# A change to a kernel

A Trainium2 kernel in Tile. Each change is traced through the code before it is run; then its result is given, and at the end why.

## The inputs

From the reference program:

~~~python
D_MODEL = 1024
BATCH = 1
SEQ = 1024
DEPTH = 1
MLA_HEADS = 8
Q_LORA = 256
KV_LORA = 128
QK_NOPE = 64
QK_ROPE = 32
V_HEAD = 64
QK_HEAD = QK_NOPE + QK_ROPE
ROPE_THETA = 10000.0
Q_BLOCK = 128
M_HEADS = 4
M_HEAD = 128
M_WIDTH = M_HEADS * M_HEAD
CONV_K = 5
CHUNK = 128
FFN_DIM = 2816
EPS = 1e-6
IN_SPLITS = (Q_LORA, KV_LORA, QK_ROPE, M_WIDTH, M_WIDTH, 4 * M_HEADS, D_MODEL, D_MODEL)
IN_DIM = Q_LORA + KV_LORA + QK_ROPE + 2 * M_WIDTH + 4 * M_HEADS + 2 * D_MODEL
kernel_name = "hybrid_mla_mlstm_macaron_block"
~~~

The reference program's inputs, by name, type and shape:

~~~text
x: float32 [1, 1024, 1024]
positions: int32 [1, 1024]
ffn1_norm_w: float32 [1, 1024]
ffn1_w_gate: float32 [1, 1024, 2816]
ffn1_w_up: float32 [1, 1024, 2816]
ffn1_w_down: float32 [1, 2816, 1024]
mix_norm_w: float32 [1, 1024]
w_in: float32 [1, 1024, 3504]
q_a_norm_w: float32 [1, 256]
w_uq: float32 [1, 256, 768]
kv_a_norm_w: float32 [1, 128]
w_uk: float32 [1, 128, 512]
w_uv: float32 [1, 128, 512]
q_norm_w: float32 [1, 96]
k_norm_w: float32 [1, 96]
w_branch_a: float32 [1, 512, 1024]
conv_w: float32 [1, 5, 512]
conv_b: float32 [1, 512]
w_mq: float32 [1, 4, 128, 128]
w_mk: float32 [1, 4, 128, 128]
w_mv: float32 [1, 4, 128, 128]
b_igate: float32 [1, 8]
b_fgate: float32 [1, 8]
m_norm_w: float32 [1, 512]
m_skip: float32 [1, 512]
w_branch_b: float32 [1, 512, 1024]
w_out: float32 [1, 1024, 1024]
ffn2_norm_w: float32 [1, 1024]
ffn2_w_gate: float32 [1, 1024, 2816]
ffn2_w_up: float32 [1, 1024, 2816]
ffn2_w_down: float32 [1, 2816, 1024]
final_norm_w: float32 [1, 1024]
~~~

## The kernel

This version passes the check below. Parts that the changes do not touch are left out, as marked.

~~~python
import math
from functools import partial
from contextlib import ExitStack
import concourse.bass as bass
import concourse.tile as tile
from concourse import mybir
from concourse.masks import make_identity
from concourse._compat import with_exitstack
F32 = mybir.dt.float32
F32R = mybir.dt.float32r
I32 = mybir.dt.int32
AF = mybir.ActivationFunctionType
ALU = mybir.AluOpType
AX = mybir.AxisListType
PSUM = bass.MemoryType.PSUM
DRAM = bass.MemoryType.DRAM
P = 128
S = 1024
D = 1024
NT = S // P
KT = D // P
FF = 2816
NF = FF // P
EPS = 1e-6
H = 8
DH = 96
MH = 4
NSM = 432
O_M = 416
O_O = 928
O_G = 1440
O_GA = 1456
O_GB = 2480
BIG = 1e30
PI = math.pi
TWO_PI = 2 * math.pi
PI_SAFE = 3.1415925
# ... lines 38 to 40 left out
def f32(ap):
    return ap.bitcast(F32)
@with_exitstack
def block_kernel(ctx, tc, a, out):
    nc = tc.nc
    const = ctx.enter_context(tc.tile_pool(name="const", bufs=1))
    rawp = ctx.enter_context(tc.tile_pool(name="raw", bufs=2))
    nscr = ctx.enter_context(tc.tile_pool(name="nscr", bufs=2))
    small = ctx.enter_context(tc.tile_pool(name="small", bufs=3))
    spool = partial(tc.tile_pool, reuse_waits="tile")
    dram = ctx.enter_context(tc.tile_pool(name="dram", bufs=1, space=DRAM))
    big = ctx.enter_context(tc.tile_pool(name="big", bufs=1))
    ident = const.tile([P, P], F32, name="ident")
    make_identity(nc, ident)
    mhalf = const.tile([P, 32], F32, name="mhalf")
    nc.gpsimd.memset(mhalf, -0.5)
    x = []
    def x_tiles(st, side):
        xp = st.enter_context(spool(name="xpool", bufs=1, side=side))
        x[:] = [xp.tile([P, D], F32, name=f"x{t}") for t in range(NT)]
    x_d = dram.tile([S, D], F32, name="x_d")
    qk_d = dram.tile([S, 2 * H * DH], F32, name="qk_d")
    v_d = dram.tile([S, 512], F32, name="v_d")
    ga_d = dram.tile([D, S], F32, name="ga_d")
    gb_d = dram.tile([D, S], F32, name="gb_d")
    bm_d = dram.tile([512, S], F32, name="bm_d")
    mw_d = dram.tile([2, 64, P], F32, name="mw_d")
    def mm3(ps, wH, wL, mH, mL, start, stop):
        nc.tensor.matmul(ps, wH, mH, start=start, stop=False)
        nc.tensor.matmul(ps, wH, mL, start=False, stop=False)
        nc.tensor.matmul(ps, wL, mH, start=False, stop=stop)
    def row_bc(dst, src):
        n = src.shape[0]
        nc.sync.dma_start(out=dst, in_=src.rearrange("(o n) -> o n", o=1).broadcast_to([P, n]))
    def rstd_of(ms, n):
        rs = small.tile([P, n], F32, name="rs", tag=f"rs{n}")
        nc.gpsimd.tensor_tensor(out=rs, in0=ms, in1=mhalf[:, :n], op=ALU.pow)
        return rs
    def mean_eps(ss, n, inv):
        ms = small.tile([P, n], F32, name="ms", tag=f"ms{n}")
        nc.vector.tensor_scalar(out=ms, in0=ss, scalar1=inv, scalar2=EPS, op0=ALU.mult, op1=ALU.add)
        return ms
    def raw_tile():
        return rawp.tile([P, D], F32, name="raw", tag="raw")
    def rms_x(t, w_bc, xn, pool=False):
        ss = small.tile([P, 1], F32, name="ss", tag="ss")
        nc.scalar.activation(out=xn, in_=x[t], func=AF.Square, accum_out=ss)
        rs = rstd_of(mean_eps(ss, 1, 1.0 / D), 1)
        if pool:
            nc.gpsimd.tensor_scalar(out=xn, in0=x[t], scalar1=rs, scalar2=1.0, op0=ALU.mult, op1=ALU.mult)
            nc.gpsimd.tensor_tensor(out=xn, in0=xn, in1=w_bc, op=ALU.mult)
        else:
            nc.vector.scalar_tensor_tensor(out=xn, in0=x[t], scalar=rs, in1=w_bc, op0=ALU.mult, op1=ALU.mult)
        return xn
    def big_tiles(names):
        return [big.tile([P, KT, 512], F32R, name=n, tag=f"big{i}") for i, n in enumerate(names)]
    def norm_weight(src):
        w = big.tile([P, D], F32, name="nw", tag="nw")
        row_bc(w, src)
        return w
    def to_features(t, xn, XH, XL):
        c = slice((t % 4) * P, (t % 4 + 1) * P)
        for k in range(0, KT, 4):
            ps = psA.tile([P, 4, P], F32, name="psT", tag="a")
            for i in range(4):
                nc.tensor.transpose(ps[:, i, :], xn[:, (k + i) * P:(k + i + 1) * P], ident)
            h = XH[t // 4][:, k:k + 4, c]
            nc.scalar.activation(out=h, in_=ps, func=AF.Copy)
            nc.vector.tensor_tensor(out=XL[t // 4][:, k:k + 4, c], in0=ps, in1=f32(h), op=ALU.subtract)
    def xn_tile(pools, t):
        if t % 4 < 2:
            return nscr.tile([P, D], F32, name="xn", tag="xn")
        return f32(pools[2].tile([P, D], F32R, name="xn", tag=("hH", "hL")[t % 2]))
    def norm_steps(pools, weight, names):
        st = {"xn": {}}
        def step(t, skew=2):
            if t == 0:
                st["w"] = norm_weight(weight)
                st["X"] = big_tiles(names)
            if t < NT:
                st["xn"][t] = rms_x(t, st["w"], xn_tile(pools, t), t in (1, 3, 5))
            if t >= skew:
                to_features(t - skew, st["xn"].pop(t - skew), st["X"][0::2], st["X"][1::2])
            return st["X"]
        return step, st
    last_load = [None]
    def split(H_, L_, src, raw):
        last_load[0] = nc.sync.dma_start(out=raw, in_=src).ins
        nc.scalar.activation(out=H_, in_=raw, func=AF.Copy)
        nc.gpsimd.tensor_tensor(out=L_, in0=raw, in1=f32(H_), op=ALU.subtract)
    def load_cols(pool, src, nk, tag):
        raw = raw_tile()[:, :nk * P].rearrange("p (k f) -> p k f", k=nk)
        H_ = pool.tile([P, KT, P], F32R, name=tag + "H", tag=tag + "H")[:, :nk, :]
        L_ = pool.tile([P, KT, P], F32R, name=tag + "L", tag=tag + "L")[:, :nk, :]
        split(H_, L_, src.rearrange("(k p) f -> p k f", p=P), raw)
        return H_, L_
    def load_rows(pool, src, tag):
        raw = raw_tile()
        H_ = pool.tile([P, D], F32R, name=tag + "H", tag=tag + "H")
        L_ = pool.tile([P, D], F32R, name=tag + "L", tag=tag + "L")
        split(H_, L_, src, raw)
        return H_, L_
    def blocks(nf, produce, scale, after_tile, before_last=None):
        def down(chunks, last):
            n = len(chunks)
            for t in range(NT):
                po = psB.tile([P, D], F32, name="po", tag="b")
                ts_ = slice(t * P, (t + 1) * P)
                for dh in range(2):
                    ds_ = slice(dh * 512, (dh + 1) * 512)
                    for i, (hH, hL, dH, dL) in enumerate(chunks):
                        mm3(po[:, ds_], hH[:, ts_], hL[:, ts_], dH[:, ds_], dL[:, ds_], i == 0, i == n - 1)
                nc.vector.scalar_tensor_tensor(out=x[t], in0=po, scalar=scale, in1=x[t], op0=ALU.mult, op1=ALU.add)
                if last:
                    after_tile(t)
# ... lines 156 to 166 left out
    def split_h(hp, parts):
        hH = hp.tile([P, S], F32R, name="hH", tag="hH")
        hL = hp.tile([P, S], F32R, name="hL", tag="hL")
        for hf in range(2):
            hs = slice(hf * 512, (hf + 1) * 512)
            u = parts(hf)
            nc.scalar.activation(out=hH[:, hs], in_=u, func=AF.Copy)
            nc.vector.tensor_tensor(out=hL[:, hs], in0=u, in1=f32(hH[:, hs]), op=ALU.subtract)
        return hH, hL
    def ffn(wg, wu, wd, XH, XL, pools, after_tile, before_last=None, hooks={}, first=None):
        wgup, wdp, hp, tmp = pools
        def produce(f):
            if (f, 0) in hooks:
                hooks[f, 0]()
            fs = slice(f * P, (f + 1) * P)
            if f == 0 and first:
                (gH, gL), (uH, uL) = first
            else:
                gH, gL = load_cols(wgup, wg[:, fs], KT, "g")
                uH, uL = load_cols(wgup, wu[:, fs], KT, "u")
            dH, dL = load_rows(wdp, wd[fs, :], "d")
            def part(hf):
                if hf and (f, 1) in hooks:
                    hooks[f, 1]()
                pg = psA.tile([P, 512], F32, name="pg", tag="a")
                pu = psA.tile([P, 512], F32, name="pu", tag="a")
                for pp, wH, wL in ((pg, gH, gL), (pu, uH, uL)):
                    for k in range(KT):
                        mm3(pp, wH[:, k, :], wL[:, k, :], XH[hf][:, k, :], XL[hf][:, k, :], k == 0, k == KT - 1)
                s = tmp.tile([P, 512], F32, name="s", tag="s")
                nc.scalar.activation(out=s, in_=pg, func=AF.Silu)
                nc.vector.tensor_tensor(out=s, in0=pu, in1=s, op=ALU.mult)
                return s
            hH, hL = split_h(hp, part)
            return hH, hL, dH, dL
        blocks(NF, produce, 0.5, after_tile, before_last)
    def ffn_pools(st, st2, side="left"):
        wgup = st.enter_context(spool(name="wgu", bufs=2, side=side))
        hp = st.enter_context(spool(name="hp", bufs=3))
        wdp = st2.enter_context(spool(name="wdp", bufs=3))
        return wgup, wdp, hp, st2.enter_context(spool(name="ftmp", bufs=2))
    cs = const.tile([P, 2, NT, 16], F32, name="cs")
    wcn = const.tile([P, 384], F32, name="wcn")
    wqk = const.tile([P, 2, DH], F32, name="wqk")
    gbias = const.tile([P, 2, 8], F32, name="gbias")
    mcol = const.tile([P, 8, MH], F32, name="mcol")
    gt = const.tile([P, 2, 8, 8], F32, name="gt")
    def constants():
        R = raw_tile()
        def part(o, shape):
            n = math.prod(shape)
            v = R[:, o:o + n]
            return v.rearrange("p (a b c) -> p a b c", a=shape[0], b=shape[1]) if len(shape) == 3 else \
                v.rearrange("p (a b) -> p a b", a=shape[0]) if len(shape) == 2 else v
# ... lines 221 to 255 left out
    psA = psum.enter_context(spool(name="psA", bufs=4, space=PSUM))
    psB = psum.enter_context(spool(name="psB", bufs=2, space=PSUM))
    ffn1 = ctx.enter_context(ExitStack())
    ffn1b = ctx.enter_context(ExitStack())
    pools = ffn_pools(ffn1, ffn1b)
    with ExitStack() as st:
        x_tiles(st, "right")
        X1 = big_tiles(["XH0", "XL0", "XH1", "XL1"])
        fw1 = a["ffn1_w_gate"][0], a["ffn1_w_up"][0], a["ffn1_w_down"][0]
        first = []
        for t in range(NT):
# ... lines 267 to 269 left out
            if t in (1, 3):
                first.append(load_cols(pools[0], fw1[t // 2][:, 0:P], KT, "gu"[t // 2]))
        xn1 = {}
        def norm1(t):
            xn1[t] = rms_x(t, w1, xn_tile(pools, t), t in ())
        def turn1(t):
            to_features(t, xn1.pop(t), X1[0::2], X1[1::2])
        for t in range(4):
            norm1(t)
            turn1(t)
        for t in range(4, NT):
            norm1(t)
        step1, mid = norm_steps(pools, a["mix_norm_w"][0], ["HH0", "HL0", "HH1", "HL1"])
        w_in = a["w_in"][0]
        wsm = []
        def load_small():
            for k in range(0, KT, 2):
                tag = "gu"[k // 2 % 2]
                raw = raw_tile()[:, :2 * NSM].rearrange("p (k f) -> p k f", k=2)
                rows = w_in[k * P:(k + 2) * P, :].rearrange("(k p) f -> p k f", p=P)
                nc.sync.dma_start(out=raw[:, :, 0:O_M], in_=rows[:, :, 0:O_M])
                nc.sync.dma_start(out=raw[:, :, O_M:NSM], in_=rows[:, :, O_G:O_G + 16])
                wH, wL = [pools[0].tile([P, 2, NSM], F32R, name="ws" + n, tag=tag + n) for n in "HL"]
                nc.scalar.activation(out=wH, in_=raw, func=AF.Copy)
                nc.gpsimd.tensor_tensor(out=wL, in0=raw, in1=f32(wH), op=ALU.subtract)
                wsm.append((wH, wL))
        def start_mix(t):
            nc.sync.dma_start(out=x_d[t * P:(t + 1) * P, :], in_=x[t])
            step1(t)
        ffn(*fw1, X1[0::2], X1[1::2], pools, start_mix, load_small,
            {(0, 1): lambda: [turn1(t) for t in range(4, NT)], (3, 0): constants}, first)
    HH, HL = mid["X"][0::2], mid["X"][1::2]
    def in_cols(wcol, o, evac, between=None):
        wH, wL = load_cols(wcol, w_in[:, o:o + P], KT, "d")
        for hf in range(2):
            if hf and between is not None:
                between()
            ps = psA.tile([P, 512], F32, name="pin", tag="a")
            for k in range(KT):
                mm3(ps, wH[:, k, :], wL[:, k, :], HH[hf][:, k, :], HL[hf][:, k, :], k == 0, k == KT - 1)
            evac(hf, ps)
    def gate_cols(wcol, gst, o, dst, f, between=None):
        def evac(hf, ps):
            g = gst.tile([P, 512], F32, name="gst", tag="s")
            nc.scalar.activation(out=g, in_=ps, func=AF.Copy)
            nc.scalar.dma_start(out=dst[f * P:(f + 1) * P, hf * 512:(hf + 1) * 512], in_=g)
        in_cols(wcol, o + f * P, evac, between)
    ffn1b.close()
    right = ctx.enter_context(ExitStack())
    wcol = right.enter_context(spool(name="wcol", bufs=2, side="right"))
    gst = right.enter_context(spool(name="gst", bufs=2, side="right"))
    with ExitStack() as st:
# ... lines 322 to 324 left out
        def load_up():
            for k in range(2):
                w = [pools[2].tile([P, 768], F32R, name="uq" + n, tag="h" + n) for n in "HL"]
                split(*w, a["w_uq"][0, k * P:(k + 1) * P, :], raw_tile()[:, :768])
                uq.append(w)
            ukv.extend(pools[2].tile([P, 2, 512], F32R, name="ukv" + n, tag="h" + n) for n in "HL")
            raw = raw_tile().rearrange("p (i f) -> p i f", i=2)
            for i, n in enumerate(("w_uk", "w_uv")):
                nc.sync.dma_start(out=raw[:, i, :], in_=a[n][0])
            nc.scalar.activation(out=ukv[0], in_=raw, func=AF.Copy)
            nc.gpsimd.tensor_tensor(out=ukv[1], in0=raw, in1=f32(ukv[0]), op=ALU.subtract)
        def latents(t):
            hf, c = t // 4, slice((t % 4) * P, (t % 4 + 1) * P)
            ps = psA.tile([P, 512], F32, name="psm", tag="a")
            for k in range(KT):
                mm3(ps[:, :NSM], HH[hf][:, k, c], HL[hf][:, k, c], wsm[k // 2][0][:, k % 2, :], wsm[k // 2][1][:, k % 2, :], k == 0, k == KT - 1)
            csm = ft.tile([P, NSM], F32, name="csm", tag="csm")
            nc.scalar.activation(out=csm, in_=ps[:, :NSM], func=AF.Copy)
            gin = csm[:, O_M:NSM].rearrange("p (g h) -> p g h", g=2)
            nc.vector.tensor_tensor(out=gt[:, :, 0:4, t], in0=gin[:, :, 0:4], in1=gbias[:, :, 0:4], op=ALU.add)
            nc.vector.tensor_tensor(out=gt[:, :, 4:8, 7 - t], in0=gin[:, :, 4:8], in1=gbias[:, :, 4:8], op=ALU.add)
            cn = ft.tile([P, 384], F32, name="cn", tag="cn")
            ss2 = small.tile([P, 2], F32, name="ss2", tag="ss2")
            ms2 = small.tile([P, 2], F32, name="ms2", tag="ms2")
            for i, (o, n) in enumerate(((0, 256), (256, 128))):
                nc.scalar.activation(out=cn[:, o:o + n], in_=csm[:, o:o + n], func=AF.Square, accum_out=ss2[:, i:i + 1])
                nc.vector.tensor_scalar(out=ms2[:, i:i + 1], in0=ss2[:, i:i + 1], scalar1=1.0 / n, scalar2=EPS, op0=ALU.mult, op1=ALU.add)
            rs2 = rstd_of(ms2, 2)
            for i, (o, n) in enumerate(((0, 256), (256, 128))):
                nc.vector.scalar_tensor_tensor(out=cn[:, o:o + n], in0=csm[:, o:o + n], scalar=rs2[:, i:i + 1],
                                               in1=wcn[:, o:o + n], op0=ALU.mult, op1=ALU.mult)
            return csm, cn
        def turn_latents(csm, cn):
            pc = psA.tile([P, 4, P], F32, name="pc", tag="a")
            for i in range(3):
                nc.tensor.transpose(pc[:, i, :], cn[:, i * P:(i + 1) * P], ident)
            cH = ft.tile([P, 3, P], F32R, name="cH", tag="cH")
            cL = ft.tile([P, 3, P], F32R, name="cL", tag="cL")
            nc.scalar.activation(out=cH, in_=pc[:, 0:3, :], func=AF.Copy)
            nc.vector.tensor_tensor(out=cL, in0=pc[:, 0:3, :], in1=f32(cH), op=ALU.subtract)
            return csm, cH, cL
        def heads(t, csm, cH, cL):
            qk = ft.tile([P, 2 * H, DH], F32, name="qk", tag="qk")
            nc.gpsimd.tensor_copy(out=qk[:, 8:16, 64:96], in_=csm[:, 384:416].unsqueeze(1).broadcast_to([P, 8, 32]))
            pq = psB.tile([P, 2, 512], F32, name="pq", tag="b")
# ... lines 370 to 374 left out
            pkv = psB.tile([P, 2, 512], F32, name="pkv", tag="b")
# ... lines 376 to 378 left out
            vt = ft.tile([P, 512], F32, name="vt", tag="vt")
# ... lines 380 to 382 left out
        def norm_rope(t, qk):
            ssk = small.tile([P, 16], F32, name="ssk", tag="ssk")
            for i in range(2):
                s_ = ft1.tile([P, 8, DH], F32, name="sqk", tag="sqk")
# ... lines 387 to 393 left out
            for i in range(2):
                rt = ft1.tile([P, 2, 8, 2, 16], F32, name="rt", tag="rt")
# ... lines 396 to 401 left out
                nc.vector.tensor_tensor(out=qk[:, hs, 64:80], in0=tc_[:, :, 0], in1=ts_[:, :, 1], op=ALU.subtract)
                nc.vector.tensor_tensor(out=qk[:, hs, 80:96], in0=tc_[:, :, 1], in1=ts_[:, :, 0], op=ALU.add)
            nc.sync.dma_start(out=qk_d[t * P:(t + 1) * P, :], in_=qk.rearrange("p h d -> p (h d)"))
        ahead, lat = {}, {}
# ... lines 406 to 409 left out
        def turn_next(t):
            if t < NT:
                lat[t] = turn_latents(*ahead.pop(t))
# ... lines 413 to 420 left out
    with ExitStack() as st:
        m2 = st.enter_context(spool(name="ml2", bufs=2))
        m1 = st.enter_context(spool(name="ml1", bufs=1))
        gp = st.enter_context(spool(name="gate", bufs=1))
        mc = st.enter_context(spool(name="mlc", bufs=3))
        m3 = st.enter_context(spool(name="ml3", bufs=2))
        G = 64
        FW, BW = slice(0, 32), slice(32, 64)
        def gtile(name, n=P):
            return gp.tile([G, n], F32, name=name)
        def project(h, meanwhile=lambda: None):
            mi = m2.tile([P, S + 4], F32, name="mi", tag="mi")
            wm = m2.tile([P, 3, P], F32, name="wm", tag="wm")
            qT = m2.tile([P, NT, P], F32, name="qT", tag="qT")
            kT = m2.tile([P, NT, P], F32, name="kT", tag="kT")
            va = m2.tile([P, NT, P + 1], F32, name="va", tag="va")
            ot = m3.tile([P, S], F32, name="ot", tag="ot")
            xc = m3.tile([P, S], F32, name="xc", tag="xc")
            meanwhile()
            nc.gpsimd.memset(mi[:, 0:2], 0.0)
            nc.gpsimd.memset(mi[:, S + 2:S + 4], 0.0)
            in_cols(wcol, O_M + h * P, lambda hf, ps: nc.scalar.activation(
                out=mi[:, 2 + hf * 512:514 + hf * 512], in_=ps, func=AF.Copy))
            meanwhile()
            acc = nscr.tile([P, S], F32, name="acc", tag="xn")
            nc.scalar.activation(out=acc, in_=mi[:, 0:S], func=AF.Identity, scale=mcol[:, 0, h:h + 1], bias=mcol[:, 5, h:h + 1])
            for j in range(1, 5):
                nc.vector.scalar_tensor_tensor(out=acc, in0=mi[:, j:j + S], scalar=mcol[:, j, h:h + 1], in1=acc, op0=ALU.mult, op1=ALU.add)
            nc.scalar.activation(out=xc, in_=acc, func=AF.Silu)
            for i, n in enumerate(("w_mq", "w_mk", "w_mv")):
                nc.sync.dma_start(out=wm[:, i, :], in_=a[n][0, h])
            in_cols(wcol, O_O + h * P, lambda hf, ps: nc.scalar.activation(
                out=ot[:, hf * 512:(hf + 1) * 512], in_=ps, func=AF.Sigmoid))
            meanwhile()
            nc.gpsimd.memset(va[:, :, P:P + 1], 1.0)
            pv = psB.tile([P, NT, P], F32, name="pv", tag="b")
            for c in range(NT):
                nc.tensor.matmul(pv[:, c, :], mi[:, 2 + c * P:2 + (c + 1) * P], wm[:, 2, :], start=True, stop=True)
            nc.scalar.activation(out=va[:, :, 0:P], in_=pv, func=AF.Copy)
            for i, (dst, sc) in enumerate(((qT, 1.0), (kT, float(P ** -0.5)))):
                for hf in range(2):
                    ps = psA.tile([P, 512], F32, name="pqk", tag="a")
                    nc.tensor.matmul(ps, wm[:, i, :], xc[:, hf * 512:(hf + 1) * 512], start=True, stop=True)
                    nc.scalar.activation(out=dst[:, hf * 4:(hf + 1) * 4, :], in_=ps.rearrange("p (c t) -> p c t", c=4), func=AF.Copy, scale=sc)
            return xc, ot, va, qT, kT
        gate_out = []
        def gate_math():
            pg = psA.tile([G, 2, P], F32, name="pgt", tag="a")
            for i in range(2):
                nc.tensor.transpose(pg[:, i, :], gt[:, i].rearrange("p a b -> p (a b)"), ident)
            gi, lf, t1, b_, A_, z = (gtile(n) for n in ("gi", "lf", "t1", "b_", "A_", "z"))
# ... lines 472 to 477 left out
            onesg = gtile("onesg")
            nc.gpsimd.memset(onesg, 1.0)
            zerog = gtile("zerog")
            nc.gpsimd.memset(zerog, 0.0)
            nc.vector.tensor_tensor_scan(out=b_[FW], data0=onesg[FW], data1=lf[FW], initial=0.0, op0=ALU.mult, op1=ALU.add)
            nc.vector.tensor_tensor_scan(out=b_[BW, ::-1], data0=onesg[BW], data1=lf[BW, ::-1], initial=0.0, op0=ALU.mult, op1=ALU.add)
            asr = gtile("asr")
            nc.vector.tensor_tensor(out=asr, in0=gi, in1=b_, op=ALU.subtract)
            nc.vector.tensor_tensor_scan(out=A_[FW], data0=zerog[FW], data1=asr[FW], initial=-BIG, op0=ALU.add, op1=ALU.max)
            nc.vector.tensor_tensor_scan(out=A_[BW, ::-1], data0=zerog[BW], data1=asr[BW, ::-1], initial=-BIG, op0=ALU.add, op1=ALU.max)
            last = gp.tile([G, 2], F32, name="last")
# ... lines 489 to 492 left out
            pr = psA.tile([1, 2, G], F32, name="pr", tag="a")
            for i in range(2):
                nc.tensor.transpose(pr[:, i, :], last[:, i:i + 1], ident[:G, :G])
            seq = gp.tile([1, 2, 8, 9], F32, name="seq")
# ... lines 497 to 499 left out
            mall = gp.tile([1, 8, 9], F32, name="mall")
            nc.vector.tensor_tensor_scan(out=mall.rearrange("p a b -> p (a b)"), data0=seq[:, 0].rearrange("p a b -> p (a b)"),
                                         data1=seq[:, 1].rearrange("p a b -> p (a b)"), initial=0.0, op0=ALU.max, op1=ALU.add)
            rows = gp.tile([1, 3, G], F32, name="rows")
            nc.vector.tensor_copy(out=rows[:, 0].rearrange("p (a b) -> p a b", b=8), in_=mall[:, :, 0:8])
            nc.vector.tensor_tensor(out=rows[:, 1], in0=rows[:, 0], in1=pr[:, 0, :], op=ALU.max)
            nc.vector.tensor_tensor(out=rows[:, 2], in0=rows[:, 0], in1=rows[:, 1], op=ALU.subtract)
            nc.scalar.activation(out=rows[:, 2], in_=rows[:, 2], func=AF.Exp)
            one1 = gp.tile([1, P], F32, name="one1")
            nc.vector.memset(one1, 1.0)
            yield
            pd = psA.tile([P, G + 2], F32, name="pd", tag="a")
            nc.tensor.matmul(pd[:, 0:G], one1, rows[:, 2], start=True, stop=True)
            decay = gp.tile([P, G], F32, name="decay")
# ... lines 514 to 516 left out
            mcl = gp.tile([G, 2], F32, name="mcl")
            nc.vector.tensor_copy(out=mcl, in_=pd[:G, G:G + 2])
            mneg = gp.tile([G, 1], F32, name="mneg")
            nc.vector.tensor_scalar(out=mneg, in0=mcl[:, 1:2], scalar1=-1.0, scalar2=None, op0=ALU.mult)
            M_, iw, em, ws = gtile("M_"), gtile("iw"), gtile("em"), gtile("ws")
            nc.vector.tensor_scalar(out=M_, in0=A_, scalar1=mcl[:, 0:1], scalar2=None, op0=ALU.max)
            nc.scalar.activation(out=iw, in_=M_, func=AF.Exp, scale=-1.0, bias=mcl[:, 0:1])
            nc.sync.dma_start(out=mw_d[0], in_=M_)
# ... lines 525 to 529 left out
            pt = psA.tile([P, 3, G], F32, name="ptt", tag="a")
            for i, src in enumerate((asr, em, ws)):
                nc.tensor.transpose(pt[:, i, :], src, ident[:G, :G])
            gT = gp.tile([P, 3, G], F32, name="gT")
            nc.vector.tensor_copy(out=gT, in_=pt)
            gate_out.extend((decay, gT))
        def cell(h, decay, gT, xc, ot, va, qT, kT):
            pk = psB.tile([P, NT, P], F32, name="pk", tag="b")
# ... lines 538 to 540 left out
            for d in range(2):
                r0 = d * 32 + h * 8
                order = slice(None, None, -1) if d else slice(None)
                dm_ = m1.tile([P, NT, P], F32, name="dm", tag=f"dm{d}")
# ... lines 545 to 549 left out
                qi_ = m1.tile([P, NT, P], F32, name="qi", tag=f"qi{d}")
                nc.sync.dma_start(out=qi_, in_=mw_d[1:2, r0:r0 + 8, :].broadcast_to([P, NT, P]))
                nc.gpsimd.tensor_tensor(out=qi_, in0=qi_, in1=qT[:, order, :], op=ALU.mult)
                kw_ = m1.tile([P, NT, P], F32, name="kw", tag=f"kw{d}")
# ... lines 554 to 557 left out
            pS = psB.tile([P, NT, P], F32, name="pS", tag="b")
            for c in range(NT):
                nc.tensor.matmul(pS[:, c, :], kT[:, c, :], qT[:, c, :], start=True, stop=True)
            for d in range(2):
                order = slice(None, None, -1) if d else slice(None)
                nc.vector.tensor_tensor(out=dm[d], in0=pS[:, order, :], in1=dm[d], op=ALU.mult)
            num = [m3.tile([P, NT, P + 1], F32, name="num", tag="num") for d in range(2)]
            C = [None, None]
            pn = [None, None]
            for j in range(NT):
                for d in range(2):
                    r0 = d * 32 + h * 8
                    c = 7 - j if d else j
                    if j % 2 == 0:
                        pn[d] = psA.tile([P, 2, P + 1], F32, name="pn", tag="a")
                    if j < NT - 1:
                        pkv = psA.tile([P, P + 1], F32, name="pkv2", tag="a")
# ... lines 575 to 578 left out
                    if j < NT - 1:
                        Cn = mc.tile([P, P + 1], F32, name="C", tag=f"C{d}")
# ... lines 581 to 585 left out
                    if j % 2:
                        nc.scalar.activation(out=num[d][:, j - 1:j + 1, :], in_=pn[d], func=AF.Copy)
            hsum = nscr.tile([P, S], F32, name="hsum", tag="xn").rearrange("p (c t) -> p c t", c=NT)
            for d in range(2):
                r0 = d * 32 + h * 8
                dn = small.tile([P, 8], F32, name="dn", tag="dn")
# ... lines 592 to 598 left out
                else:
                    nc.vector.tensor_tensor(out=num[d][:, :, 0:P], in0=num[d][:, :, 0:P], in1=dnb, op=ALU.mult)
                    nc.gpsimd.tensor_tensor(out=hsum, in0=hsum, in1=num[d][:, ::-1, 0:P], op=ALU.add)
            sq = num[0][:, :, 0:P]
            nc.scalar.activation(out=sq, in_=hsum, func=AF.Square)
            ssm = small.tile([P, 8], F32, name="ssm", tag="ssm")
            nc.vector.tensor_reduce(out=ssm, in_=sq, axis=AX.X, op=ALU.add)
            rs = rstd_of(mean_eps(ssm, 8, 1.0 / P), 8)
            nc.gpsimd.tensor_tensor(out=hsum, in0=hsum, in1=rs.unsqueeze(2).broadcast_to([P, NT, P]), op=ALU.mult)
            ph = psB.tile([P, NT, P], F32, name="ph", tag="b")
            for c in range(NT):
                nc.tensor.transpose(ph[:, c, :], hsum[:, c, :], ident)
            nc.scalar.activation(out=xc, in_=xc, func=AF.Copy, scale=mcol[:, 7, h:h + 1])
            nc.vector.scalar_tensor_tensor(out=xc, in0=ph.rearrange("p c t -> p (c t)"), scalar=mcol[:, 6, h:h + 1], in1=xc, op0=ALU.mult, op1=ALU.add)
            nc.gpsimd.tensor_tensor(out=xc, in0=xc, in1=ot, op=ALU.mult)
            nc.gpsimd.dma_start(out=bm_d[h * P:(h + 1) * P, :], in_=xc)
        steps = gate_math()
        def step_gates():
            next(steps, None)
        nxt = project(0, step_gates)
        for h in range(MH):
# ... lines 620 to 622 left out
            cell(h, *gate_out, *cur)
            gate_cols(wcol, gst, O_GB, gb_d, 2 * h)
            if h + 1 < MH:
                gate_cols(wcol, gst, O_GB, gb_d, 2 * h + 1)
    psum.close()
    with ExitStack() as st:
        psA = psT = st.enter_context(spool(name="psT", bufs=4, space=PSUM))
        psS = st.enter_context(spool(name="psS", bufs=2, space=PSUM))
        qkp = st.enter_context(spool(name="qkp", bufs=1))
        atp = st.enter_context(spool(name="atp", bufs=2))
        pep = st.enter_context(spool(name="pep", bufs=3))
        php = st.enter_context(spool(name="php", bufs=2))
        tok, vhl, qkT = {}, {}, {}
        def load_pair(h):
            for i in range(2):
                v = qkp.tile([P, NT, 2 * DH], F32, name=f"tok{i}", tag=f"tok{i}")
                o = (i * H + h) * DH
                nc.sync.dma_start(out=v, in_=qk_d[:, o:o + 2 * DH].rearrange("(t p) d -> p t d", p=P))
                tok[h, i] = v
            vr = raw_tile()
            nc.sync.dma_start(out=vr.rearrange("p (t d) -> p t d", t=NT), in_=v_d[:, h * 64:(h + 2) * 64].rearrange("(t p) d -> p t d", p=P))
            w = qkp.tile([P, NT, 2, 2, 64], F32R, name="vhl", tag="vhl")
            vr = vr.rearrange("p (t h d) -> p t h d", t=NT, h=2)
            nc.scalar.activation(out=w[:, :, :, 0, :], in_=vr, func=AF.Copy)
            nc.gpsimd.tensor_tensor(out=w[:, :, :, 1, :], in0=vr, in1=f32(w[:, :, :, 0, :]), op=ALU.subtract)
            vhl[h] = w
        def prep(h, i):
            src = tok[h - h % 2, i]
            TH = atp.tile([DH, NT, P], F32R, name=f"TH{i}", tag=f"TH{i}")
            TL = atp.tile([DH, NT, P], F32R, name=f"TL{i}", tag=f"TL{i}")
            for t in range(0, NT, 4):
                pT = psT.tile([P, 4, P], F32, name="pT", tag="a")
                for j in range(4):
                    nc.tensor.transpose(pT[:DH, j, :], src[:, t + j, (h % 2) * DH:(h % 2 + 1) * DH], ident)
                nc.scalar.activation(out=TH[:, t:t + 4], in_=pT[:DH], func=AF.Copy)
                nc.vector.tensor_tensor(out=TL[:, t:t + 4], in0=pT[:DH], in1=f32(TH[:, t:t + 4]), op=ALU.subtract)
            qkT[h, i] = (TH, TL)
        def scores(h, t):
            qH, qL = qkT[h, 0]
            kH, kL = qkT[h, 1]
            pS = psS.tile([P, S], F32, name="pSc", tag="b")
            for hf in range(2):
                mm3(pS[:, hf * 512:(hf + 1) * 512], qH[:, t, :], qL[:, t, :],
                    kH[:, hf * 4:(hf + 1) * 4, :], kL[:, hf * 4:(hf + 1) * 4, :], True, True)
            nm = small.tile([P, 1], F32, name="nm", tag="nm")
            nc.vector.tensor_reduce(out=nm, in_=pS, axis=AX.X, op=ALU.max, negate=True)
            pe = pep.tile([P, S], F32, name="pe", tag="pe")
            sm = small.tile([P, 1], F32, name="sm", tag="sm")
            nc.scalar.activation(out=pe, in_=pS, func=AF.Exp, bias=nm, accum_out=sm)
            ri = small.tile([P, 1], F32, name="ri", tag="ri")
            nc.vector.reciprocal(out=ri, in_=sm)
            nc.gpsimd.tensor_scalar(out=pe, in0=pe, scalar1=ri, scalar2=1.0, op0=ALU.mult, op1=ALU.mult)
            return pe
        def turn(pe, PH, PL, j):
            c = slice(j * P, (j + 1) * P)
            for k in range(0, NT, 4):
                pP = psT.tile([P, 4, P], F32, name="pP", tag="a")
                for i in range(4):
                    nc.tensor.transpose(pP[:, i, :], pe[:, (k + i) * P:(k + i + 1) * P], ident)
                nc.scalar.activation(out=PH[:, k:k + 4, c], in_=pP, func=AF.Copy)
                nc.vector.tensor_tensor(out=PL[:, k:k + 4, c], in0=pP, in1=f32(PH[:, k:k + 4, c]), op=ALU.subtract)
        def weigh(h, qb, PH, PL):
            po = psT.tile([P, 256], F32, name="pav", tag="a")
# ... lines 686 to 689 left out
            lo = qkp.tile([P, 256], F32, name="lo", tag="lo")
# ... lines 691 to 699 left out
        N = H * NT
        LEAD = 2
        pes, P2, todo = {}, {}, None
        for s in range(N + LEAD + 1):
            if s < N:
                h, t = divmod(s, NT)
                pes[s] = scores(h, t)
                if s == 1:
                    gate_cols(wcol, gst, O_GB, gb_d, KT - 1)
                if s == 2:
# ... lines 710 to 715 left out
                if h + 1 < H:
                    if t == 2 and h % 2:
                        load_pair(h + 1)
                    if t == 4:
                        prep(h + 1, 0)
                    if t == 5:
                        prep(h + 1, 1)
            u = s - LEAD
            if 0 <= u < N:
                if u % 2 == 0:
                    P2 = [php.tile([P, NT, 256], F32R, name=n, tag=n) for n in ("PH", "PL")]
# ... lines 727 to 732 left out
    with ExitStack() as st:
        psA = st.enter_context(spool(name="psA4", bufs=4, space=PSUM))
        psB = st.enter_context(spool(name="psB4", bufs=2, space=PSUM))
        x_tiles(st, "left")
        pools = ffn_pools(st, st, "right")
        wgup, wdp, hp, tmp = pools
        def produce(f):
# ... lines 740 to 743 left out
            for src in (gb_d, ga_d):
                g = nscr.tile([P, S], F32, name="sg", tag="xn")
# ... lines 746 to 753 left out
            def part(hf):
                hs = slice(hf * 512, (hf + 1) * 512)
                for (wH, wL), mH, mL, g in ((Wb, bH, bL, sg[0]), (Wa, aH, aL, sg[1])):
                    p_ = psA.tile([P, 512], F32, name="pbr", tag="a")
                    for k in range(4):
                        mm3(p_, wH[:, k, :], wL[:, k, :], mH[:, k, hs], mL[:, k, hs], k == 0, k == 3)
                    nc.vector.tensor_tensor(out=g[:, hs], in0=p_, in1=g[:, hs], op=ALU.mult)
                s = tmp.tile([P, 512], F32, name="s", tag="s")
                nc.gpsimd.tensor_tensor(out=s, in0=sg[0][:, hs], in1=sg[1][:, hs], op=ALU.add)
                return s
            hH, hL = split_h(hp, part)
            return hH, hL, dH, dL
        step2, mid = norm_steps(pools, a["ffn2_norm_w"][0], ["YH0", "YL0", "YH1", "YL1"])
        blocks(KT, produce, 1.0, step2)
        def finish(t):
            if t == 0:
                mid["w"] = norm_weight(a["final_norm_w"][0])
            nc.sync.dma_start(out=out[0, t * P:(t + 1) * P, :], in_=rms_x(t, mid["w"], xn_tile(pools, t)))
        Y = mid["X"]
        ffn(a["ffn2_w_gate"][0], a["ffn2_w_up"][0], a["ffn2_w_down"][0], Y[0::2], Y[1::2], pools, finish,
            hooks={(0, 1): lambda: [step2(NT), step2(NT + 1)]})
_INS = ["x", "positions", "ffn1_norm_w", "ffn1_w_gate", "ffn1_w_up", "ffn1_w_down", "mix_norm_w", "w_in",
# ... lines 776 to 778 left out
def kernel(**inputs):
# ... lines 780 to 784 left out
    for name in _INS:
        v = np.ascontiguousarray(inputs[name])
        arrays[f"in_{name}"] = v
        args[name] = nc.dram_tensor(f"in_{name}", v.shape, mybir.dt.from_np(v.dtype), kind="ExternalInput").ap()
    out = nc.dram_tensor("out_0", (1, S, D), F32, kind="ExternalOutput").ap()
# ... lines 790 to 794 left out
~~~

## The check

Each version is built for the chip and then run in the instruction-level simulator with its race detector on. The run must end, and the outputs must be finite and agree with the reference within bounds. A version can fail by a data race, a semaphore race, a deadlock, NaN or inf, wrong values, a read of memory that it has not written, or a refusal by the build. The simulator fills memory that was never written with NaN and refuses most reads of bytes that still belong to an earlier tile. Tile gives a tile its slot at its first write; tiles of one tag take their slots in the order in which the code first writes them, while other ready work may be reordered; a deadlock over slots is found when the kernel is built.

## Change 1, to the kernel above

~~~diff
--- before.py
+++ after.py
@@ -1,5 +1,6 @@
 import math
 from functools import partial
+from itertools import chain
 from contextlib import ExitStack
 import concourse.bass as bass
 import concourse.tile as tile
@@ -180,7 +181,7 @@
                 hooks[f, 0]()
             fs = slice(f * P, (f + 1) * P)
             if f == 0 and first:
-                (gH, gL), (uH, uL) = first
+                (gH, gL), (uH, uL) = first[:2]
             else:
                 gH, gL = load_cols(wgup, wg[:, fs], KT, "g")
                 uH, uL = load_cols(wgup, wu[:, fs], KT, "u")
@@ -188,11 +189,14 @@
             def part(hf):
                 if hf and (f, 1) in hooks:
                     hooks[f, 1]()
-                pg = psA.tile([P, 512], F32, name="pg", tag="a")
-                pu = psA.tile([P, 512], F32, name="pu", tag="a")
-                for pp, wH, wL in ((pg, gH, gL), (pu, uH, uL)):
-                    for k in range(KT):
-                        mm3(pp, wH[:, k, :], wL[:, k, :], XH[hf][:, k, :], XL[hf][:, k, :], k == 0, k == KT - 1)
+                if f == 0 and hf == 0 and first:
+                    pg, pu = first[2]()
+                else:
+                    pg = psA.tile([P, 512], F32, name="pg", tag="a")
+                    pu = psA.tile([P, 512], F32, name="pu", tag="a")
+                    for pp, wH, wL in ((pg, gH, gL), (pu, uH, uL)):
+                        for k in range(KT):
+                            mm3(pp, wH[:, k, :], wL[:, k, :], XH[hf][:, k, :], XL[hf][:, k, :], k == 0, k == KT - 1)
                 s = tmp.tile([P, 512], F32, name="s", tag="s")
                 nc.scalar.activation(out=s, in_=pg, func=AF.Silu)
                 nc.vector.tensor_tensor(out=s, in0=pu, in1=s, op=ALU.mult)
@@ -271,14 +275,23 @@
                 first.append(load_cols(pools[0], fw1[t // 2][:, 0:P], KT, "gu"[t // 2]))
         xn1 = {}
         def norm1(t):
-            xn1[t] = rms_x(t, w1, xn_tile(pools, t), t in ())
+            xn1[t] = rms_x(t, w1, xn_tile(pools, t))
         def turn1(t):
             to_features(t, xn1.pop(t), X1[0::2], X1[1::2])
-        for t in range(4):
-            norm1(t)
-            turn1(t)
-        for t in range(4, NT):
-            norm1(t)
+        def start():
+            po = psB.tile([P, 2, 512], F32, name="pgu", tag="b")
+            for c in range(0, 512, 256):
+                for t in (c // P, c // P + 1):
+                    norm1(t)
+                    turn1(t)
+                if c:
+                    for t in range(4, NT):
+                        norm1(t)
+                cs_ = slice(c, c + 256)
+                for i, (wH, wL) in enumerate(first):
+                    for k in range(KT):
+                        mm3(po[:, i, cs_], wH[:, k, :], wL[:, k, :], X1[0][:, k, cs_], X1[1][:, k, cs_], k == 0, k == KT - 1)
+            return po[:, 0, :], po[:, 1, :]
         step1, mid = norm_steps(pools, a["mix_norm_w"][0], ["HH0", "HL0", "HH1", "HL1"])
         w_in = a["w_in"][0]
         wsm = []
@@ -297,7 +310,7 @@
             nc.sync.dma_start(out=x_d[t * P:(t + 1) * P, :], in_=x[t])
             step1(t)
         ffn(*fw1, X1[0::2], X1[1::2], pools, start_mix, load_small,
-            {(0, 1): lambda: [turn1(t) for t in range(4, NT)], (3, 0): constants}, first)
+            {(0, 1): lambda: [turn1(t) for t in range(4, NT)], (3, 0): constants}, (*first, start))
     HH, HL = mid["X"][0::2], mid["X"][1::2]
     def in_cols(wcol, o, evac, between=None):
         wH, wL = load_cols(wcol, w_in[:, o:o + P], KT, "d")
@@ -314,6 +327,16 @@
             nc.scalar.activation(out=g, in_=ps, func=AF.Copy)
             nc.scalar.dma_start(out=dst[f * P:(f + 1) * P, hf * 512:(hf + 1) * 512], in_=g)
         in_cols(wcol, o + f * P, evac, between)
+    def gate_halves(wcol, gst, o, dst, f):
+        wH, wL = load_cols(wcol, w_in[:, o + f * P:o + (f + 1) * P], KT, "d")
+        for hf in range(2):
+            ps = psA.tile([P, 512], F32, name="pin", tag="a")
+            for k in range(KT):
+                mm3(ps, wH[:, k, :], wL[:, k, :], HH[hf][:, k, :], HL[hf][:, k, :], k == 0, k == KT - 1)
+            g = gst.tile([P, 512], F32, name="gst", tag="s")
+            nc.scalar.activation(out=g, in_=ps, func=AF.Copy)
+            nc.scalar.dma_start(out=dst[f * P:(f + 1) * P, hf * 512:(hf + 1) * 512], in_=g)
+            yield
     ffn1b.close()
     right = ctx.enter_context(ExitStack())
     wcol = right.enter_context(spool(name="wcol", bufs=2, side="right"))
@@ -435,7 +458,7 @@
             kT = m2.tile([P, NT, P], F32, name="kT", tag="kT")
             va = m2.tile([P, NT, P + 1], F32, name="va", tag="va")
             ot = m3.tile([P, S], F32, name="ot", tag="ot")
-            xc = m3.tile([P, S], F32, name="xc", tag="xc")
+            xc = mc.tile([P, S], F32, name="xc", tag="xc")
             meanwhile()
             nc.gpsimd.memset(mi[:, 0:2], 0.0)
             nc.gpsimd.memset(mi[:, S + 2:S + 4], 0.0)
@@ -533,7 +556,7 @@
             gT = gp.tile([P, 3, G], F32, name="gT")
             nc.vector.tensor_copy(out=gT, in_=pt)
             gate_out.extend((decay, gT))
-        def cell(h, decay, gT, xc, ot, va, qT, kT):
+        def cell(h, filler, decay, gT, xc, ot, va, qT, kT):
             pk = psB.tile([P, NT, P], F32, name="pk", tag="b")
             for c in range(NT):
                 nc.tensor.transpose(pk[:, c, :], kT[:, c, :], ident)
@@ -558,9 +581,11 @@
             pS = psB.tile([P, NT, P], F32, name="pS", tag="b")
             for c in range(NT):
                 nc.tensor.matmul(pS[:, c, :], kT[:, c, :], qT[:, c, :], start=True, stop=True)
-            for d in range(2):
-                order = slice(None, None, -1) if d else slice(None)
-                nc.vector.tensor_tensor(out=dm[d], in0=pS[:, order, :], in1=dm[d], op=ALU.mult)
+            for j in range(0, NT, 4):
+                for d in range(2):
+                    sc = pS[:, ::-1, :] if d else pS
+                    nc.vector.tensor_tensor(out=dm[d][:, j:j + 4, :], in0=sc[:, j:j + 4, :], in1=dm[d][:, j:j + 4, :], op=ALU.mult)
+            next(filler)
             num = [m3.tile([P, NT, P + 1], F32, name="num", tag="num") for d in range(2)]
             C = [None, None]
             pn = [None, None]
@@ -585,6 +610,7 @@
                         C[d] = Cn
                     if j % 2:
                         nc.scalar.activation(out=num[d][:, j - 1:j + 1, :], in_=pn[d], func=AF.Copy)
+            eng = ENG(h)
             hsum = nscr.tile([P, S], F32, name="hsum", tag="xn").rearrange("p (c t) -> p c t", c=NT)
             for d in range(2):
                 r0 = d * 32 + h * 8
@@ -598,20 +624,24 @@
                     nc.vector.tensor_tensor(out=hsum, in0=num[d][:, :, 0:P], in1=dnb, op=ALU.mult)
                 else:
                     nc.vector.tensor_tensor(out=num[d][:, :, 0:P], in0=num[d][:, :, 0:P], in1=dnb, op=ALU.mult)
-                    nc.gpsimd.tensor_tensor(out=hsum, in0=hsum, in1=num[d][:, ::-1, 0:P], op=ALU.add)
+                    eng.tensor_tensor(out=hsum, in0=hsum, in1=num[d][:, ::-1, 0:P], op=ALU.add)
             sq = num[0][:, :, 0:P]
             nc.scalar.activation(out=sq, in_=hsum, func=AF.Square)
             ssm = small.tile([P, 8], F32, name="ssm", tag="ssm")
             nc.vector.tensor_reduce(out=ssm, in_=sq, axis=AX.X, op=ALU.add)
             rs = rstd_of(mean_eps(ssm, 8, 1.0 / P), 8)
-            nc.gpsimd.tensor_tensor(out=hsum, in0=hsum, in1=rs.unsqueeze(2).broadcast_to([P, NT, P]), op=ALU.mult)
+            eng.tensor_tensor(out=hsum, in0=hsum, in1=rs.unsqueeze(2).broadcast_to([P, NT, P]), op=ALU.mult)
+            return hsum
+        def leave(h, hsum, xc, ot):
+            nc.scalar.activation(out=xc, in_=xc, func=AF.Copy, scale=mcol[:, 7, h:h + 1])
             ph = psB.tile([P, NT, P], F32, name="ph", tag="b")
             for c in range(NT):
                 nc.tensor.transpose(ph[:, c, :], hsum[:, c, :], ident)
-            nc.scalar.activation(out=xc, in_=xc, func=AF.Copy, scale=mcol[:, 7, h:h + 1])
             nc.vector.scalar_tensor_tensor(out=xc, in0=ph.rearrange("p c t -> p (c t)"), scalar=mcol[:, 6, h:h + 1], in1=xc, op0=ALU.mult, op1=ALU.add)
             nc.gpsimd.tensor_tensor(out=xc, in0=xc, in1=ot, op=ALU.mult)
             nc.gpsimd.dma_start(out=bm_d[h * P:(h + 1) * P, :], in_=xc)
+        ENG = lambda h: nc.vector
+        G_B = (0, 2, 3, 5, 8)
         steps = gate_math()
         def step_gates():
             next(steps, None)
@@ -620,10 +650,12 @@
             cur = nxt
             if h + 1 < MH:
                 nxt = project(h + 1, step_gates)
-            cell(h, *gate_out, *cur)
-            gate_cols(wcol, gst, O_GB, gb_d, 2 * h)
-            if h + 1 < MH:
-                gate_cols(wcol, gst, O_GB, gb_d, 2 * h + 1)
+            g0, g1 = G_B[h:h + 2]
+            fill = chain(*(gate_halves(wcol, gst, O_GB, gb_d, g) for g in range(g0, g1)))
+            hsum = cell(h, fill, *gate_out, *cur)
+            leave(h, hsum, *cur[:2])
+            for _ in range(2 * (g1 - g0) - 1 if h + 1 < MH else 2):
+                next(fill)
     psum.close()
     with ExitStack() as st:
         psA = psT = st.enter_context(spool(name="psT", bufs=4, space=PSUM))
@@ -646,17 +678,17 @@
             nc.scalar.activation(out=w[:, :, :, 0, :], in_=vr, func=AF.Copy)
             nc.gpsimd.tensor_tensor(out=w[:, :, :, 1, :], in0=vr, in1=f32(w[:, :, :, 0, :]), op=ALU.subtract)
             vhl[h] = w
-        def prep(h, i):
+        def prep(h, i, parts=(0, 4)):
             src = tok[h - h % 2, i]
-            TH = atp.tile([DH, NT, P], F32R, name=f"TH{i}", tag=f"TH{i}")
-            TL = atp.tile([DH, NT, P], F32R, name=f"TL{i}", tag=f"TL{i}")
-            for t in range(0, NT, 4):
+            if 0 in parts:
+                qkT[h, i] = [atp.tile([DH, NT, P], F32R, name=f"T{n}{i}", tag=f"T{n}{i}") for n in "HL"]
+            TH, TL = qkT[h, i]
+            for t in parts:
                 pT = psT.tile([P, 4, P], F32, name="pT", tag="a")
                 for j in range(4):
                     nc.tensor.transpose(pT[:DH, j, :], src[:, t + j, (h % 2) * DH:(h % 2 + 1) * DH], ident)
                 nc.scalar.activation(out=TH[:, t:t + 4], in_=pT[:DH], func=AF.Copy)
                 nc.vector.tensor_tensor(out=TL[:, t:t + 4], in0=pT[:DH], in1=f32(TH[:, t:t + 4]), op=ALU.subtract)
-            qkT[h, i] = (TH, TL)
         def scores(h, t):
             qH, qL = qkT[h, 0]
             kH, kL = qkT[h, 1]
@@ -704,9 +736,9 @@
             if s < N:
                 h, t = divmod(s, NT)
                 pes[s] = scores(h, t)
-                if s == 1:
-                    gate_cols(wcol, gst, O_GB, gb_d, KT - 1)
-                if s == 2:
+                if s < 3:
+                    next(fill)
+                if s == 3:
                     aH, aL, bH, bL = [v.rearrange("p k t -> p (k t)").rearrange("p (j t) -> p j t", j=4)
                                       for v in big_tiles(["aH", "aL", "bH", "bL"])]
                     right.close()
@@ -716,10 +748,8 @@
                 if h + 1 < H:
                     if t == 2 and h % 2:
                         load_pair(h + 1)
-                    if t == 4:
-                        prep(h + 1, 0)
-                    if t == 5:
-                        prep(h + 1, 1)
+                    if 3 <= t < 7:
+                        prep(h + 1, (t - 3) // 2, ((t - 3) % 2 * 4,))
             u = s - LEAD
             if 0 <= u < N:
                 if u % 2 == 0:
~~~

### Trace

1. The diff in order:
 - The import adds `chain`.
 - `ffn` takes `first[:2]`. For f = 0, hf = 0 it calls `first[2]()` in place of two psA tiles.
 - `start()` moves the norms and transposes into that call and fills a psB tile `[P, 2, 512]`.
 - `gate_halves` is a generator with one yield per half.
 - `xc` goes from m3 (2 buffers) to mc (3 buffers).
 - `cell` gains `filler`, multiplies `dm` in pieces of four chunks, and uses VectorE for two `hsum` operations. Its tail becomes `leave`.
 - `G_B` redistributes the eight gate columns.
 - `prep` takes `parts`.
 - In attention, `next(fill)` runs at s < 3, and `big_tiles` plus `right.close()` move from s = 2 to s = 3.

2. Does `start()` keep both halves of each PSUM group? `po` is 4096 B, so `po[:, 0, :]` is one bank and `po[:, 1, :]` the next. For c = 0, eight k trips per bank finish columns 0–255. For c = 256, `k == 0` restarts the same bank. By the Trainium skill's PSUM page, a first matmul clears bits over the whole bank, not data. The left group is already complete, so its sums stay.

3. Are the X columns written before use? At c = 0, `turn1(0)` and `turn1(1)` fill columns 0–255 of `X1[0]` and `X1[1]`. At c = 256, t = 2 and 3 fill the rest. The enumerated `first` is the outer two-entry list, so i = 0 is gate and i = 1 is up. The second `ffn` has `first=None` and takes the else branch.

4. Can the slots lock there? `split_h` names `hH` before `parts(0)`, but its first write follows. Tag hH is written in the order xn2, xn6, h0, and there are three slots. No release comes after a write that needs it.

5. Does the generator count agree?
 - h = 0: gates 0 and 1 give four yields, one in `cell` and 3 after.
 - h = 1: gate 2, 1 + 1.
 - h = 2: gates 3 and 4, 1 + 3.
 - h = 3: gates 5, 6 and 7 give six yields: 1, then 2, then three at s = 0, 1, 2.
 
 All eight gates are written and no `next` overruns. After `psum.close()`, `psA` names the psT pool, so gate 6's second half uses an open pool. The last read of HH is issued at s = 2, before `big_tiles` and `right.close()` at s = 3.

6. `prep` at t = 3, 4, 5, 6 gives (i, part) = (0, 0), (0, 4), (1, 0), (1, 4). Part 0 creates TH and TL before part 4 looks them up. `load_pair` at t = 2 precedes them. This closes.

7. Are the `cell` operands legal? `sc[:, j:j + 4, :]` of the reversed view pairs the same chunks as before, with one PSUM input on VectorE. `hsum`, `num` and `rs` are in SBUF. `leave` receives `cur[:2]`, which is `xc, ot`, and `ENG` is bound before the first call. Nothing is wrong here.

8. Does the `xc` move fit? It adds 12288 − 8192 = 4096 B per partition in the mLSTM phase. Bytes from printed lines:
 - const: 512 + 128 + 1024 + 1536 + 768 + 64 + 128 + 512 = 4672.
 - raw 8192, nscr 8192, small about 720 (three buffers of about 240).
 - big: 4 × 16384 + 4096 = 69632. Running total 91408.
 - wcol 4 × 4096 = 16384, gst 2 × 2048 = 4096. Total 111888.
 - ml2: 2 × (4112 + 1536 + 4096 + 4096 + 4128) = 35936. Total 147824.
 - ml3 now: 2 × (4096 + 4128) = 16448. Total 164272.
 - ml1: dm, qi and kw for two directions, 6 × 4096 = 24576. Total 188848.
 - mlc now: 3 × (516 + 516 + 4096) = 15384. Total 204232.
 - gate: 13 × 512 = 6656, plus 8 + 576 + 288 + 768 + 512 + 256 + 8 + 4 + 768, is 9844. Total 214076.

9. What is the limit? The Trainium skill's SBUF page gives 224 KiB active less 16 KiB of descriptor scratch, about 208 KiB, or 212992 B. The sum is 1084 B above it. Before the change it was 209980, which fits with 3012 to spare. The one-partition and 64-partition gate tiles cannot be discounted, since their bytes are reserved on every partition.

10. Is that limit consistent with the passing phases? FFN1: 91408 + 32768 (x) + 32768 (wgu) + 24576 (hp) + 24576 (wdp) + 4096 = 210192. Attention before `right.close()`: 91408 + 20480 + 21504 (qkp) + 32768 (atp) + 12288 (pep) + 32768 (php) = 211216. Both lie just under 212992.

11. Could something printed shrink the sum? The ffn1 pools are counted as closed, and the `x` tiles are gone with their stack. big, raw, nscr, const and small are entered on `ctx` and stay open. wcol and gst live until `right.close()` in attention. ml2, ml1, gate, mlc and ml3 share one `with`. Parts of `gate_math`, `cell` and `constants` are left out; a tile there could only add bytes. `kernel`, where a different scratch size might be set, is partly left out too and is not guessed at.

12. Weighing: the PSUM, slot, generator and ordering questions all closed. The remaining fault is space: the third `xc` buffer takes the mLSTM phase about 1 KiB past usable SBUF. That would be met at build time, before any run. The doubt is the exact usable limit, since 1084 B is a narrow excess. The forecast is a refusal by the build for lack of space.

Verdict before the run: the build refuses it (chance of passing: 30 in 100).

### Result

The version was refused by the build.

~~~text
ValueError: Not enough space for pool "ml3" with 16.0625 kb per partition, max_allocated=0 in MemoryType.SB. There was 13.5 kb per partition left
  Pool allocated at kernel.py:449
  line 821, in kernel: block_kernel(tc, args, out)
~~~

## Trying a fix

Step 8 found it: `xc` in `mc` adds 4096 B. Pool "ml3" needs 16.0625 kb, or 2 × (4096 + 4128) = 16448 B; 13.5 kb, or 13824 B, was left. The message makes the shortage 2624 B, so returning `xc` to `m3` suffices.

~~~diff
--- before.py
+++ after.py
@@ -459,5 +459,5 @@
             va = m2.tile([P, NT, P + 1], F32, name="va", tag="va")
             ot = m3.tile([P, S], F32, name="ot", tag="ot")
-            xc = mc.tile([P, S], F32, name="xc", tag="xc")
+            xc = m3.tile([P, S], F32, name="xc", tag="xc")
             meanwhile()
             nc.gpsimd.memset(mi[:, 0:2], 0.0)
~~~

Without 12288 B in `mlc`, 26112 B remain for `ml3`, which then needs 24640 B, leaving 1472 B. Two `xc` slots suffice: `leave(h)` makes the last use of head h before `project(h + 2)` writes again. The remaining risk is a fault that the refusal hid, in `start`, the carried `fill` generator or the later `right.close()`; steps 2 to 7 of the trace found none. Chance of passing: 87 in 100.

The patched version passed the check.

The run confirms that with `xc` back in `m3` the phase fits and the whole check passes; the patched version was not run on a chip. The patch cures the fault. It gives up the third `xc` buffer, and with it the room for one more head's `xc` in flight. Keeping that buffer would need at least 2624 B from other pools open in that phase. The rest of the change stays.

## Why change 1 failed

A pool must fit the bytes that the pools open with it leave; the message gives the size of "ml3" and the bytes left. The pools are entered in the order ml2, ml1, gate, mlc, ml3, so growth in mlc is reported at ml3, although ml3 itself shrank. Before the change `xc` had two buffers instead of three, and the phase fitted with 1472 B to spare.

On a chip. The build refuses this version, so no program exists and nothing reaches a chip.

The trace in hindsight. Steps 8 and 9 decided it: they summed the mLSTM phase and blamed the third `xc` buffer.

Step 9's printed sum is 1084 B above 212992 B, but the real shortage is 2624 B. Its "3012 to spare" is false: the kernel before the change had 1472 B. Step 12 is false where it takes the first figure for the real excess, in "about 1 KiB past" and "1084 B is a narrow excess". The printed tiles were added correctly to 214076, but the real use is 1540 B higher if 212992 B is the limit. Likely sources are padding of small tiles and tiles in left-out lines; no run shows which.

The result settles step 12's doubt about whether the pool fits. The refusal left steps 2 to 7 untested; the patched version, which keeps the lines they treat, passed the check.

To carry over. When a tile with a tag of its own moves to a pool with more buffers, both pools open in the same phase, multiply its bytes by the change in buffer count and add up every pool open at that moment against the usable SBUF. Treat a sum of printed tiles as a lower bound when the margin is a few KiB.
